# A change to a kernel

A Trainium2 kernel in raw Bass. Each change is traced through the code before it is run; then its result is given, and at the end why.

## The inputs

From the reference program:

~~~python
D_MODEL = 1024
BATCH = 1
SEQ = 256
DEPTH = 2
REL_BUCKETS = 32
REL_MAX_EXACT = 16
REL_MAX_DIST = 128
ATTN_HEADS = 8
GLA_HEADS = 4
GLA_DK = 64
GLA_DV = 128
GLA_RANK = 16
GLA_TAU = 16.0
GLA_CHUNK = 64
SWA_HEADS = ATTN_HEADS
SWA_KV_HEADS = 2
SWA_DH = 64
SWA_WINDOW = 128
MOBA_HEADS = ATTN_HEADS
MOBA_KV_HEADS = 2
MOBA_DH = 128
MOBA_BLOCK = 256
MOBA_TOPK = 3
MOBA_Q_CHUNK = 32
EPS = 1e-6
A_WIDTH = GLA_HEADS * GLA_DV
B_WIDTH = SWA_HEADS * SWA_DH
C_WIDTH = MOBA_HEADS * MOBA_DH
EVEN_WIDTH = A_WIDTH + B_WIDTH
EVEN_SPLITS = (GLA_HEADS * GLA_DK, GLA_HEADS * GLA_DK, A_WIDTH, GLA_RANK, A_WIDTH,
               B_WIDTH, SWA_KV_HEADS * SWA_DH, SWA_KV_HEADS * SWA_DH, B_WIDTH)
EVEN_COLS = 2832
ODD_SPLITS = (C_WIDTH, MOBA_KV_HEADS * MOBA_DH, MOBA_KV_HEADS * MOBA_DH, C_WIDTH)
ODD_COLS = 2560
N_EVEN = (DEPTH + 1) // 2
N_ODD = DEPTH // 2
PLE_DIM = 256
N_EVEN_2 = (DEPTH + 1) // 2
N_ODD_2 = DEPTH // 2
DA_HEADS = 4
DA_HEAD_DIM = 64
ROPE_THETA = 500000.0
def setup_inputs(seed=0):
    out = dict(first_inputs(seed))
    for name, value in second_inputs(seed + 1).items():
        if name != "x":
            out[name + "_2"] = value
    for name, value in third_inputs(seed + 2).items():
        if name != "x":
            out[name + "_3"] = value
    return out
def setup_inputs(seed=0):
    import zlib
    import numpy as np
    out = dict(_drawn_inputs(seed))
    spreads = {}
    factors = {'c_ln_b_2': 2.748,
     'attn_norm_g_3': 2.7,
     'mla_q_norm_g_3': 8.0,
     'mla_kv_norm_g_3': 8.0,
     'ffn_norm_g_3': 4.087,
     'final_norm_g_3': 2.979}
    for name, (base, spread) in spreads.items():
        noise = np.random.default_rng([zlib.crc32(name.encode()), seed]).standard_normal(out[name].shape)
        drawn = base * np.exp(spread * noise) if base else spread * noise
        out[name] = jnp.asarray(drawn.astype(out[name].dtype))
    for name, factor in factors.items():
        out[name] = (out[name] * factor).astype(out[name].dtype)
    return out
~~~

## The kernel

This version passes the check below. Parts that the changes do not touch are left out, as marked.

~~~python
import concourse.bass as bass
from concourse import mybir
F32 = mybir.dt.float32
F32R = mybir.dt.float32r
I32 = mybir.dt.int32
U32 = mybir.dt.uint32
ALU = mybir.AluOpType
ACT = mybir.ActivationFunctionType
AX_X = mybir.AxisListType.X
ENG = mybir.EngineType
ds = bass.ds
P = 128
D = 1024
KT = D // P
SEQ = 256
NT = SEQ // P
META = 16
# ... lines 18 to 32 left out
TWO = (P, P)
# ... lines 34 to 45 left out
    at, table = 0, {}
# ... lines 47 to 50 left out
COLS, N_COLS = layout(
    ("norm0", 8), ("norm1", 8), ("mix0", 8), ("mix1", 8), ("ffn0", 8), ("ffn1", 8), ("ple0", 8), ("ple1", 8),
# ... lines 53 to 79 left out
    def step(self, ins):
        self.tell(ins, self.own)
# ... lines 82 to 98 left out
SIGNALS = (
# ... lines 100 to 103 left out
    "ke_made kept inverted inverse_out pair_scaled ki_copied ki_turned kr_copied kr_turned kv_added left line_stored logged masked masked_l "
    "meta_parts meta_turned mixed meta_cleared mla_roped normed ones_set pair_used out_stored outed p_loaded params parts_high parts_low "
# ... lines 106 to 109 left out
class Kernel:
    def __init__(self, nc, args, out):
# ... lines 112 to 115 left out
        self.high = buf("high", [P, RING, CHUNK], F32R)
        self.low = buf("low", [P, RING, CHUNK], F32R)
# ... lines 118 to 121 left out
        self.xT = (buf("xT_high", [P, KT, KEYS3], F32R), buf("xT_low", [P, KT, KEYS3], F32R))
# ... lines 123 to 127 left out
        self.mixT = tuple(nc.alloc_sbuf_tensor_at(f"mixT_{name}", [P, 4, SEQ], F32R, offset=mix_at + 16 * SEQ * n)
                          for n, name in enumerate(("high", "low")))
        work_at = nc.sbuf_base
        self.work = buf("work", [P, WORK])
# ... lines 132 to 137 left out
        self.ps = nc.alloc_psum_tensor("ps", [P, 8, 512], F32)
# ... lines 139 to 149 left out
        at, width = CONSTS[name]
        return self.consts[0:rows, at:at + width]
    def col(self, name, k):
        return self.col_set(name)[:, k:k + 1]
    def col_set(self, name):
        at, width = COLS[name]
        return self.const("cols")[:, at:at + width]
    def row(self, name):
        at, width = ROWS[name]
# ... lines 159 to 173 left out
def stream_part(k, flow, first, last, offset):
# ... lines 175 to 182 left out
    n, end = first - offset, last - offset
# ... lines 184 to 188 left out
        with k.nc.Fori(0, turns, engines=(ENG.SP,)) as r:
# ... lines 190 to 194 left out
def split_high(A, k, flow, c, i=0, halves=(0, 1)):
# ... lines 196 to 202 left out
def split_low(V, k, flow, c, i=0, halves=(0, 1)):
    slot = c % RING
    for half in halves:
        cols = slice(half * HALF, (half + 1) * HALF)
        V.e.wait_ge(flow.high_made, i * (2 * RING) + (2 * c + half + 1))
        V.e.tensor_tensor(k.low[:, slot, cols], k.ring[:, slot, cols], k.high[:, slot, cols].bitcast(F32),
                          ALU.subtract).then_inc(flow.split, 1)
def wait_split(T, flow, c, i=0):
    T.e.wait_ge(flow.split, i * (2 * RING) + (2 * c + 2))
def weights(k, c, lo, n):
    slot = c % RING
    return k.high[:, slot, lo:lo + n], k.low[:, slot, lo:lo + n]
def times(T, out, x, w, start, stop, **more):
    T.e.matmul(out, x[0], w[0], start=start, stop=False, **more)
    T.e.matmul(out, x[0], w[1], start=False, stop=False, **more)
    return T.e.matmul(out, x[1], w[0], start=False, stop=stop, **more)
def high_times(T, out, x, w, start, **more):
    T.e.matmul(out, x[0], w[0], start=start, stop=False, **more)
    T.e.matmul(out, x[0], w[1], start=False, stop=False, **more)
def low_times(T, out, x, w, stop, **more):
    return T.e.matmul(out, x[1], w[0], start=False, stop=stop, **more)
def wait_high(T, k, short=0):
    T.e.wait_ge(k.s["parts_high"], T.passed[k.s["parts_low"].num] - short)
def wait_low(T, k, short=0):
    T.e.wait_ge(k.s["parts_low"], T.passed[k.s["parts_low"].num] - short)
def split_high_next(A, k, c, halves=(0, 1)):
    if c < k.n_chunks + A.again:
        split_high(A, k, k.main, c, 0, halves)
def split_low_next(V, k, c, halves=(0, 1)):
# ... lines 232 to 234 left out
    step = 2 if sum(tiles) <= 256 else 1
    return [range(k0, min(k0 + step, k_tiles)) for k0 in range(0, k_tiles, step)]
def turn_pe(T, k, src, tiles, k_tiles, freed="parts_low", at=0):
    width = sum(tiles)
    banks = turn_banks(tiles, k_tiles)
    for b, ks in enumerate(banks):
        if b >= 4:
            T.e.wait_ge(*T.next(k.s[freed]))
        for n, kt in enumerate(ks):
            col = n * width
            for t, rows in enumerate(tiles):
                ins = T.e.transpose(k.ps[0:P, at + b % 4, col:col + rows], src(t, rows)[:, kt * P:(kt + 1) * P],
                                    k.const("ident", rows)[:, 0:rows])
                col += rows
        T.tell(ins, k.s["turned"])
    T.next(k.s[freed], min(4, len(banks)))
def gain_of(k, gain, kt):
    if gain in ("first", "third"):
        at = 8 * ("first", "third").index(gain) + kt
        return k.both_gains[:, at:at + 1]
    return 1.0 if gain is None else k.col(gain, kt)
def turn_act(A, k, tiles, k_tiles, high, gain=None, at=0, k0=0):
    width = sum(tiles)
    for b, ks in enumerate(turn_banks(tiles, k_tiles)):
        A.e.wait_ge(*A.next(k.s["turned"]))
        for n, kt in enumerate(ks):
            g = gain_of(k, gain, k0 + kt)
            ins = A.e.activation(high[:, kt, 0:width], k.ps[:, at + b % 4, n * width:(n + 1) * width], ACT.Copy,
                                 scale=g)
        A.tell(ins, k.s["parts_high"])
def turn_dve(V, k, tiles, k_tiles, dst, gain=None, at=0, k0=0):
    width = sum(tiles)
    high, low = dst
    for b, ks in enumerate(turn_banks(tiles, k_tiles)):
        V.e.wait_ge(*V.next(k.s["parts_high"]))
        for n, kt in enumerate(ks):
            g = gain_of(k, gain, k0 + kt)
            ins = V.e.scalar_tensor_tensor(low[:, kt, 0:width], k.ps[:, at + b % 4, n * width:(n + 1) * width], g,
                                           high[:, kt, 0:width].bitcast(F32), ALU.mult, ALU.subtract)
# ... lines 274 to 278 left out
def newton(V, k, out, var, scratch, done=None):
# ... lines 280 to 301 left out
        kt = 2 * b + n
        ins = T.e.transpose(k.ps[:, 4 + b, (n * NT + t) * P:(n * NT + t + 1) * P], k.h[:, t, kt * P:(kt + 1) * P],
                            k.const("ident"))
    return ins
def turn_pair(T, k, b, turned="turned"):
    turn_columns(T, k, b, 0)
    T.tell(turn_columns(T, k, b, 1), k.s[turned])
def turn_first(T, k, turned="turned"):
    turn_pair(T, k, 0, turned)
    turn_pair(T, k, 1, turned)
def turn_last(T, k, t, turned="turned"):
    for b in (2, 3):
        ins = turn_columns(T, k, b, t)
        if t == NT - 1:
            T.tell(ins, k.s[turned])
def turn_first_dve(V, k, gain):
    turn_dve(V, k, TWO, 4, k.xT, gain, at=4)
def turn_last_dve(V, k, gain):
    turn_dve(V, k, TWO, 4, tuple(part[:, 4:8, :] for part in k.xT), gain, at=6, k0=4)
def first_products(T, k, sem, bank):
    c = T.chunk
    high, low = k.xT
    parts = k.s["parts_low"]
    def terms(t, kt):
        x = (high[:, kt, t * P:(t + 1) * P], low[:, kt, t * P:(t + 1) * P])
        return T, k.ps[:, bank, t * CW:(t + 1) * CW], x, weights(k, c, kt * CW, CW)
    def high_products(t, kts):
        for kt in kts:
            high_times(*terms(t, kt), t == 0 and kt == 0, skip_group_check=True)
    def low_products(t, kts):
        for kt in kts:
# ... lines 333 to 345 left out
    high_products(1, range(4))
    low_products(1, range(4))
    wait_split(T, k.main, c)
    for b in range(2):
        T.next(parts)
        wait_high(T, k)
        for t in range(NT):
            high_products(t, range(4 + 2 * b, 6 + 2 * b))
        wait_low(T, k)
        for t in range(NT):
            ins = low_products(t, range(4 + 2 * b, 6 + 2 * b))
    return ins
def unread_products(T, k, n):
    zeros = Even(k).attT[:, 0, 0, :]
    for _ in range(n):
        T.e.matmul(k.ps[:, 1, 0:P], zeros, zeros, start=True, stop=True)
def start_pe(T, k):
    c, (high, low) = T.chunk, k.xT
    halves, tiles = (range(4), range(4, 6), range(6, 8)), range(NT)
    def terms(t, kt):
        x = (high[:, kt, t * P:(t + 1) * P], low[:, kt, t * P:(t + 1) * P])
        return T, k.ps[:, 0, t * CW:(t + 1) * CW], x, weights(k, c, kt * CW, CW)
    T.e.wait_ge(k.s["cleared"], 1)
    unread_products(T, k, 7)
    T.e.wait_ge(k.s["x_first"], 32)
    turn_first(T, k)
    unread_products(T, k, 6)
    T.e.wait_ge(k.s["x_last"], 16)
    turn_pair(T, k, 2)
    turn_pair(T, k, 3)
    T.next(k.s["parts_low"])
    for n, kts in enumerate(halves):
        T.next(k.s["parts_low"])
        if n == 0:
            T.e.wait_ge(k.main.split, 2 * c + 1)
        wait_high(T, k)
        if n == 1:
            wait_split(T, k.main, c)
        for t in tiles:
            for kt in kts:
                high_times(*terms(t, kt), t == 0 and kt == 0, skip_group_check=True)
        wait_low(T, k)
        for t in tiles:
            for kt in kts:
                ins = low_times(*terms(t, kt), kt == KT - 1, skip_group_check=True)
# ... lines 391 to 433 stand in the diff
    split_low(V, k, k.main, 1)
    scale_h_dve(V, k)
def first_chunk_pe(T, k):
    T.tell(first_products(T, k, k.s["added"], 0), k.main.used)
    T.chunk += 1
def first_pairs_pe(T, k, tiles):
    c = T.chunk
    high, low = k.xT
    wait_split(T, k.main, c)
    T.e.wait_ge(k.s["evac"], T.next(k.s["evac"], N_OUT)[1] - 1)
    def terms(t, kt):
        x = (high[:, kt, t * P:(t + 1) * P], low[:, kt, t * P:(t + 1) * P])
        return T, k.ps[:, 0, t * CW:(t + 1) * CW], x, weights(k, c, kt * CW, CW)
    for b in range(4):
        T.next(k.s["parts_low"])
        wait_high(T, k)
        for t in range(NT):
            if (b, t) == (1, 1):
                T.e.wait_ge(*T.next(k.s["prod_out"]))
                turn_pair(T, k, 3)
            for kt in (2 * b, 2 * b + 1):
                high_times(*terms(t, kt), t == 0 and kt == 0, skip_group_check=True)
        wait_low(T, k)
        for t in range(NT):
            for kt in (2 * b, 2 * b + 1):
                ins = low_times(*terms(t, kt), kt == KT - 1, skip_group_check=True)
    if len(tiles) > NT:
        T.e.wait_ge(*T.next(k.s["meta_parts"]))
        ins = meta_products_pe(T, k, c, range(KT))
    T.tell(ins, k.main.used)
    T.chunk += 1
def square_act(A, k, half):
    cols = slice(half * 512, (half + 1) * 512)
    for t in range(NT):
        ins = A.e.activation(k.work[:, SCR + t * 512:SCR + (t + 1) * 512], k.h[:, t, cols], ACT.Square,
                             accum_out=squares_of(k, 0)[:, 2 * half + t:2 * half + t + 1])
    return ins
def last_square_act(A, k, t):
    A.e.wait_ge(*A.next(k.s["ffn_added"]))
    A.step(A.e.activation(k.work[:, SCR + t * 512:SCR + (t + 1) * 512], k.h[:, t, 512:1024], ACT.Square,
                          accum_out=squares_of(k, 0)[:, 2 + t:3 + t]))
    A.join()
    A.tell(A.e.activation(scale_of(k)[:, t:t + 1], squares_of(k, 0)[:, 2 + t:3 + t], ACT.Sqrt, scale=1.0 / D,
                          bias=first_scale_of(k)[:, t:t + 1]), k.s["root"])
def last_scale_dve(V, k, t):
# ... lines 479 to 501 left out
def deferred_act(A, k, gain, sem, first, last, twice=False):
    turn_act(A, k, TWO, 4, k.xT[0], gain, at=4)
    A.e.wait_ge(sem, A.passed.get(sem.num, 0) + first)
    A.step(square_act(A, k, 0))
    preload(A, k, ACT.Sqrt)
    turn_act(A, k, TWO, 4, k.xT[0][:, 4:8, :], gain, at=6, k0=4)
    A.e.wait_ge(*A.next(sem, last))
    A.join()
    A.tell(square_act(A, k, 1), k.s["squared"])
# ... lines 511 to 526 left out
def scale_twice_dve(V, k, ahead=None):
# ... lines 528 to 530 left out
        ins = V.e.tensor_tensor(gained[:, t, :], k.h[:, t, :], k.wide[:, 0, :], ALU.mult)
# ... lines 532 to 550 left out
    at = WIDE_ROWS.index(name)
# ... lines 552 to 572 left out
    for kt in kts:
# ... lines 574 to 576 left out
        ins = T.e.matmul(k.ps[0:META, 2, 0:CW], k.metaT[:, kt, 0:META], w[1], start=False, stop=(kt == KT - 1),
                         skip_group_check=True)
    return ins
def meta_sum_dve(V, k, n, mat, width=CW):
# ... lines 581 to 585 left out
    for kt in range(KT):
        ins = T.e.transpose(k.ps[:, 7, kt * META:(kt + 1) * META], meta_of(k)[:, kt * P:(kt + 1) * P],
                            k.const("ident", META)[:, 0:META])
    T.tell(ins, k.s["meta_turned"])
def meta_parts_dve(V, k):
    scaled_rows = k.work[:, 6144 + D:6144 + D + KT * META].rearrange("p (k m) -> p k m", k=KT)
    high, low = k.metaT[:, :, 0:META], k.metaT[:, :, 2 * META:3 * META]
# ... lines 593 to 599 left out
    V.tell(V.e.tensor_tensor(low, scaled_rows, high.bitcast(F32), ALU.subtract), k.s["meta_parts"])
def units_signalled(u):
    return 2 * FG + FG * (u - 1) if u else 0
class Round:
    def __init__(self, k, c0, u0, n, i=0):
        par = n % 2
        self.n, self.i, self.e, self.first, self.last = n, i, n // FG, n % FG == 0, n % FG == FG - 1
# ... lines 607 to 629 left out
def dense_pe(T, k, u):
    high, low = k.xT
# ... lines 632 to 634 left out
    def products(f, c, m, kts):
        for kt in kts:
            ins = times(T, k.ps[:, 4 + f, m * SEQ:(m + 1) * SEQ], weights(k, c, kt * CW + m * P, P),
                        (high[:, kt, 0:SEQ], low[:, kt, 0:SEQ]), m == 0 and kt == 0, kt == KT - 1,
# ... lines 639 to 641 left out
        for kt in kts:
# ... lines 643 to 645 left out
    def low_products(m, kts):
        for kt in kts:
            out, w = k.ps[:, 4, m * SEQ:(m + 1) * SEQ], weights(k, c0, kt * CW + m * P, P)
            ins = T.e.matmul(out, w[0], low[:, kt, 0:SEQ], start=False, stop=(kt == KT - 1), skip_group_check=True)
# ... lines 650 to 700 left out
        ins = T.e.matmul(k.ps[:, 6, t * P:(t + 1) * P], k.const("tril")[:, P - 1:P].to_broadcast([P, P]),
                         scale_rows(k)[1][:, t, :], start=True, stop=True)
# ... lines 703 to 721 left out
        T.tell(sums(1, t, 0, c, stop=True), k.s["ffn_made"])
    sums(0, 0, 1, c)
    T.tell(sums(1, 0, 1, c, stop=True), k.s["ffn_made"])
# ... lines 725 to 732 left out
def skip_split(A, k, flow, c, i=0):
    if type(i) is not int or c < k.n_chunks + A.again:
        split_high(A, k, flow, c, i)
def skip_split_low(V, k, flow, c, i=0):
    if type(i) is not int or c < k.n_chunks + V.again:
        split_low(V, k, flow, c, i)
def dense_act(A, k, u):
    flow, c0 = k.main, A.chunk
    places, sums, (high, low) = hidden_of(k)
# ... lines 742 to 744 left out
    def parts(f, i, last=False):
        A.e.wait_ge(flow.acted, i * 2 + (units_signalled(u) + f + 1))
        if last and f == 0:
            A.e.wait_ge(*A.next(k.s["units_read"]))
        else:
            A.e.wait_ge(flow.used, i * RING + (c0 + 1 + last))
# ... lines 751 to 768 left out
def dense_dve(V, k, u):
    flow, c0 = k.main, V.chunk
    places, sums, (high, low) = hidden_of(k)
    spread, diagonal = scale_rows(k)
    def scale(f, i, c):
# ... lines 774 to 778 left out
    def parts(f, i):
        V.e.wait_ge(flow.act_high, i * 2 + (units_signalled(u) + f + 1))
        V.e.tensor_tensor(low[:, f, :], places[:, f, :], high[:, f, :].bitcast(F32), ALU.subtract).then_inc(
# ... lines 782 to 784 left out
        ins = V.e.tensor_scalar(diagonal[:, t, :], k.const("ident"), scale_of(k)[:, t:t + 1], None, ALU.mult)
# ... lines 786 to 790 left out
    scale(0, 0, c0)
    gate(0, 0)
    skip_split_low(V, k, flow, c0 + 1 + AHEAD)
    with k.nc.Fori(0, FG - 1, engines=(ENG.DVE,)) as i:
        scale(1, i, c0 + 1)
# ... lines 796 to 799 left out
        scale(0, i + 1, c0 - 1)
# ... lines 801 to 803 left out
    scale(1, FG - 1, c0)
# ... lines 805 to 877 left out
class Steps:
    def __init__(self, heads, keys, q, kk, values, blocks, scale, bias, out, dv, score, prob, outs, meta=None,
# ... lines 880 to 883 left out
        self.scale, self.bias, self.out, self.dv, self.sink, self.gate = scale, bias, out, dv, sink, gate
        self.score, self.prob, self.outs, self.meta = score, prob, outs, meta
        self.at, self.all = (0, keys[0]), sum(keys)
# ... lines 887 to 902 left out
    def whole(self, t):
        return [col for col, rows in self.blocks if rows == P][:t + 1]
# ... lines 905 to 913 left out
        bank, at = self.outs[h % 2]
# ... lines 915 to 926 left out
def turn_probs_pe(T, k, a, h):
    bank, at = a.prob[h % 2]
    n = 0
    for t in range(NT):
        for col in a.whole(t):
            ins = T.e.transpose(k.ps[:, bank, at + n * P:at + (n + 1) * P], a.logits_of(k, h, t)[:, col:col + P],
# ... lines 933 to 938 left out
def step_pe(T, k, a, s):
    scores_pe(T, k, a, s)
    h = s - 2
    if h >= 0:
# ... lines 943 to 946 left out
        for t in range(NT):
            out = a.got(k, h)[:, t * a.dv:(t + 1) * a.dv]
            last = len(a.blocks) - NT + t
            for b in range(last + 1):
                left, n = k.probT[:, h % 2, n, :], n + 1
                ins = T.e.matmul(out, left, a.values(h, b), start=(b == 0), stop=(b == last))
# ... lines 953 to 977 left out
        ins = T.e.transpose(a.pair_sums(k, p)[:, t * P:(t + 1) * P], a.inverse[:, t, :], k.const("ident"))
# ... lines 979 to 997 left out
        ins = A.e.activation(L, L, ACT.Exp, bias=nmax[:, s, t:t + 1], accum_out=total[:, s, t:t + 1])
# ... lines 999 to 1003 left out
    bank, at = a.prob[h % 2]
# ... lines 1005 to 1007 left out
    ins = A.e.copy(k.probT[:, h % 2, 0:3, :].rearrange("p b w -> p (b w)"), k.ps[:, bank, at:at + 3 * P])
    if a.meta is not None:
        ins = A.e.copy(k.probM[0:META, h % 2, :, :].rearrange("p b w -> p (b w)"), a.meta_rows(k))
# ... lines 1011 to 1042 left out
def pair_dve(V, k, a, s):
# ... lines 1044 to 1047 left out
    V.tell(V.e.tensor_tensor(a.turned[1][:, p, :], a.pair_rows(p), a.turned[0][:, p, :].bitcast(F32), ALU.subtract),
           k.s["parts_low"])
def mask_dve(V, k, a, s):
# ... lines 1051 to 1056 left out
    V.tell(V.e.scalar_tensor_tensor(a.logits(k, s), a.scores(k, s), a.scale, a.bias(s), ALU.mult, ALU.add),
# ... lines 1058 to 1062 left out
        ins = V.e.tensor_reduce(nmax[:, s, t:t + 1], a.row_of(k, s, t), AX_X, ALU.max, negate=True)
# ... lines 1064 to 1077 left out
        ins = V.e.tensor_tensor(a.out(h), got, total[:, h, :].unsqueeze(2).to_broadcast([P, NT, a.dv]), ALU.mult)
# ... lines 1079 to 1083 left out
def sinks_pool(G, k):
    a = Even(k).swa(k)
    G.e.wait_ge(k.s["params"], 128)
# ... lines 1087 to 1091 left out
def set_up_sync(k):
# ... lines 1093 to 1104 left out
    sp.dma_start(k.small[:, 200:202].bitcast(I32), a["positions"]).then_inc(s["params"], 16)
    sp.dma_start(k.rows[:, :], a["rows"].to_broadcast([P, N_ROWS])).then_inc(s["params"], 16)
    sp.dma_start(e.up, a["gla_up"]).then_inc(s["params"], 16)
    sp.dma_start(e.b_up, a["gla_b"].to_broadcast([P, 256])).then_inc(s["params"], 16)
    bucket = k.logit[0:33, :, :, :].rearrange("p a t k -> p a (t k)")
    for kind in range(2):
        sp.dma_start(bucket[:, kind, 0:512], a["buckets"][:, kind * 512:(kind + 1) * 512]).then_inc(s["params"], 16)
    sp.wait_ge(s["masked"], 1)
    sp.dma_start(k.small[0:32, 192:200], a["rel_bias"]).then_inc(s["params"], 16)
    sp.dma_start(k.consts[:, FIRST:N_CONST], a["consts"][:, FIRST:N_CONST]).then_inc(s["params"], 16)
# ... lines 1115 to 1127 left out
def bias_vectors_pe(T, k):
    bucket = k.logit[0:33, :, :, :].rearrange("p a t k -> p a (t k)")
    T.e.wait_ge(k.s["params"], 128)
    for kind in range(2):
        ins = T.e.matmul(k.ps[0:8, 6 + kind, 0:BIAS], k.small[0:33, 192:200], bucket[:, kind, 0:BIAS],
                         start=True, stop=True)
    T.tell(ins, k.s["bias_made"])
def bias_vectors_act(A, k):
    A.e.wait_ge(*A.next(k.s["bias_made"]))
    line = k.mix[0:8, 0, 0:2 * BIAS].rearrange("p (b w) -> p b w", b=2)
    A.step(A.e.copy(line, k.ps[0:8, 6:8, 0:BIAS]))
    A.join()
    A.e.dma_start(k.bias_line.rearrange("b (h w) -> h b w", h=8), line).then_inc(k.s["line_stored"], 16)
def bias_rows_act(A, k):
    A.e.wait_ge(k.s["line_stored"], 16)
# ... lines 1143 to 1154 left out
def chunk_pe(T, k, m, tiles, after=None, within=None, bank=None):
    c = T.chunk
    high, low = k.xT
# ... lines 1158 to 1162 left out
    for t, rows in enumerate(tiles):
# ... lines 1164 to 1168 left out
        for kt in range(KT if t < NT else 0):
            if t == 0 and kt == 4 and within is not None:
                within()
            x = (high[:, kt, t * P:t * P + rows], low[:, kt, t * P:t * P + rows])
# ... lines 1173 to 1178 left out
def evac_act(A, k, dst, m, func=None, at=None, r=None, bank=None):
    A.e.wait_ge(k.main.used, A.chunk + 1)
    got = k.ps[:, m % 2 if bank is None else bank, :].rearrange("p (t w) -> p t w", t=NT)
    at = m * CW if at is None else at
    if r is None:
        ins = A.e.activation(dst[:, :, at:at + CW], got, func or ACT.Copy)
    else:
        for t in range(NT):
            ins = A.e.activation(dst[:, t, at:at + CW], got[:, t, :], func or ACT.Copy, scale=r[:, t:t + 1])
    A.tell(ins, k.s["evac"])
    A.chunk += 1
def half_pe(T, k, n, part, fresh=False):
    c, t, bank = T.chunk, n % NT, n % 3
    high, low = k.xT
# ... lines 1193 to 1197 left out
        at = 4 * (n // 4) + kt
# ... lines 1199 to 1202 left out
        for kt in pair:
            high_times(*terms(kt), kt == 0)
        wait_low(T, k, 1 - part)
        for kt in pair:
            ins = low_times(*terms(kt), kt == 3)
    else:
        for kt in pair:
# ... lines 1210 to 1216 left out
def half_dve(V, k, n, banks=None):
# ... lines 1218 to 1225 left out
def last_halves_pe(T, k, router=False, fresh=True):
    added = k.s["added"]
    for n in (4, 5, 6):
        for part in range(2):
# ... lines 1230 to 1236 left out
    for part in range(2):
        half_pe(T, k, 7, part)
def last_halves_dve(V, k, c, gain, banks=None):
# ... lines 1240 to 1243 left out
    turn_first_dve(V, k, gain)
# ... lines 1245 to 1304 left out
            lambda n: bias[:, head(n), :], lambda n: k.mix[:, :, 512 + head(n) * 64:512 + (head(n) + 1) * 64], 64,
            (6, 7), ((3, 0), (4, 0)), ((3, 384), (4, 384)), sink=lambda n: sinks[:, head(n):head(n) + 1], paired=True)
EVEN_BANKS, SWA_BANKS = (2, 3), (5, 2)
EVEN_GATES, EVEN_LAST = {7: 1024, 8: 1280, 9: 1536, 10: 1792}, 5
def even_bank(m):
    return EVEN_LAST if m == 10 else m % 2
def half_scale(k):
    return k.small[:, 56:58]
def gate_chunk_pe(T, k, m, slot):
    c, (high, low) = T.chunk, k.xT
    wait_split(T, k.main, c)
    evac = T.next(k.s["evac"])
    if m < 10:
        T.e.wait_ge(*evac)
        order = [(t, half) for t in range(NT) for half in range(2)]
    else:
        order = [(t, half) for half in range(2) for t in range(NT)]
    for j, (t, half) in enumerate(order):
        for kt in range(4 * half, 4 * half + 4):
            x = (high[:, kt, t * P:(t + 1) * P], low[:, kt, t * P:(t + 1) * P])
            ins = times(T, k.ps[:, even_bank(m), t * CW:(t + 1) * CW], x, weights(k, c, kt * CW, CW),
                        kt == 0 and (t == 0 or m < 10), kt == KT - 1, skip_group_check=True)
        if j == 3:
            T.tell(ins, k.main.used)
        slot(j)
    T.chunk += 1
def tanh_act(A, k, g, m):
    A.e.wait_ge(k.main.used, A.chunk + 1)
    at, got = EVEN_GATES[m], k.ps[:, even_bank(m), :].rearrange("p (t w) -> p t w", t=NT)
    for t in range(NT):
        ins = A.e.activation(g.pr[:, t, at:at + CW], got[:, t, :], ACT.Tanh, scale=half_scale(k)[:, t:t + 1])
    A.tell(ins, k.s["tanh_made"])
    A.sent[k.s["evac"].num] += 1
    A.chunk += 1
def gate_dve(V, k, g, m):
    at, got = EVEN_GATES[m], k.ps[:, even_bank(m), :].rearrange("p (t w) -> p t w", t=NT)
    V.e.wait_ge(*V.next(k.s["tanh_made"]))
    gate = g.pr[:, :, at:at + CW]
    V.e.scalar_tensor_tensor(gate, gate, 1.0, got, ALU.add, ALU.mult).then_inc(k.s["evac"], 1)
def rows_of(h):
    return slice(64 * (h % 2), 64 * (h % 2 + 1))
def down_pe(T, k, g):
    T.e.wait_ge(*T.next(k.s["down_split"]))
    for kt in range(KT):
        w = tuple(part[:, kt, :] for part in g.down_parts)
        ins = times(T, k.ps[0:16, 2, 0:SEQ], w, (k.xT[0][:, kt, 0:SEQ], k.xT[1][:, kt, 0:SEQ]), kt == 0, kt == KT - 1)
    T.tell(ins, k.s["down_made"])
def gate_pe(T, k, g):
    T.e.wait_ge(*T.next(k.s["down_ready"]))
    for t in range(NT):
        ins = T.e.matmul(k.ps[:, 3, t * 256:(t + 1) * 256], g.downT[:, t * P:(t + 1) * P], g.up, start=True, stop=True)
    T.tell(ins, k.s["z_made"])
def sums_pe(T, k, g):
    T.e.wait_ge(*T.next(k.s["gated"]))
    for t in range(NT):
        T.e.matmul(k.ps[:, 4, t * 256:(t + 1) * 256], k.const("tri"), g.g[:, t, :], start=True, stop=True)
        T.e.matmul(k.ps[:, 5, t * 256:(t + 1) * 256], k.const("same"), g.g[:, t, :], start=True, stop=True)
        for pair in range(2):
            ins = T.e.matmul(k.ps[:, 6, (pair * NT + t) * 2:(pair * NT + t) * 2 + 2],
                             g.g[:, t, pair * P:(pair + 1) * P], k.const("half"), start=True, stop=True)
    T.tell(ins, k.s["summed"])
def gla_scores_pe(T, k, g):
    heads_made(T, k)
    T.e.wait_ge(*T.next(k.s["kd_made"]))
    for h in range(4):
        for t in range(NT):
            cols = slice(t * P, (t + 1) * P)
            ins = T.e.matmul(g.out(k, h)[:, cols], g.keT[rows_of(h), h // 2, cols], g.qeT[rows_of(h), h // 2, cols],
                             start=True, stop=True)
    T.tell(ins, k.s["gla_scored"])
    for n in range(3):
        t, lo = n // 2, 64 * (n % 2)
        for h in range(4):
            ins = T.e.matmul(k.ps[rows_of(h), (6, 7, 2)[n], h // 2 * P:(h // 2 + 1) * P],
                             g.kd[lo:lo + 64, t, h * 64:(h + 1) * 64], g.value(t, h)[lo:lo + 64, :],
                             start=True, stop=True)
    T.tell(ins, k.s["kv_added"])
def gla_out_pe(T, k, g):
    T.e.wait_ge(*T.next(k.s["kept"]))
    for h in range(4):
        for t in range(NT):
            T.e.matmul(g.out(k, h)[:, t * P:(t + 1) * P], g.attT[:, h, t, :], g.value(t, h), start=(t == 0 and h < 2),
                       stop=False, skip_group_check=True)
    T.e.wait_ge(*T.next(k.s["states"]))
    for pair, blocks in ((0, (2, 3)), (1, (2, 3)), (0, (1,)), (1, (1,))):
        for n in blocks:
            t, lo = n // 2, 64 * (n % 2)
            for h in (2 * pair, 2 * pair + 1):
                ins = T.e.matmul(g.out(k, h)[lo:lo + 64, t * P:(t + 1) * P],
                                 g.qeT[rows_of(h), pair, n * 64:(n + 1) * 64],
                                 g.state[rows_of(h), n - 1, pair * P:(pair + 1) * P], start=False, stop=True,
                                 skip_group_check=True)
    T.tell(ins, k.s["gla_made"])
def even_pe(T, k):
    g = Even(k)
# ... lines 1400 to 1410 stand in the diff
    chunk_pe(T, k, 2, TWO, after2)
    chunk_pe(T, k, 3, TWO)
    def after4(t):
        if t == 0:
            T.e.wait_ge(*T.next(k.s["ke_made"]))
            Jobs(T, k, g.jobs, EVEN_BANKS).pe(T, k, range(2))
    chunk_pe(T, k, 4, TWO, after4)
    def after5(t):
        if t == 0:
            T.e.wait_ge(*T.next(k.s["cleared"]))
            gla_scores_pe(T, k, g)
    chunk_pe(T, k, 5, TWO, after5)
    def after6(t):
        if t == 1:
            gla_out_pe(T, k, g)
    chunk_pe(T, k, 6, TWO, after6)
    jobs = Jobs(T, k, g.swa_jobs, SWA_BANKS)
    def after7(j):
        if j == 1:
            T.e.wait_ge(*T.next(k.s["copied"]))
            T.e.wait_ge(k.s["evac"], T.passed[k.s["evac"].num] + 1)
            jobs.pe(T, k, range(2))
        if j == 3:
            heads_made_first(T, k, jobs, 2)
            step_pe(T, k, a, 0)
    gate_chunk_pe(T, k, 7, after7)
    def after8(j):
        if j == 0:
            jobs.pe(T, k, range(2, 3))
        else:
            step_pe(T, k, a, j)
    gate_chunk_pe(T, k, 8, after8)
    heads_made(T, k)
    gate_chunk_pe(T, k, 9, lambda j: step_pe(T, k, a, 4 + j))
    def after10(j):
        if j < 2:
            step_pe(T, k, a, 8 + j)
        if j == 2:
            T.e.wait_ge(*T.next(k.s["gla_done"]))
            T.e.wait_ge(k.s["evac"], T.passed[k.s["evac"].num] + 1)
            turn_pe(T, k, k.mix_tile, TWO, 4, at=1)
    gate_chunk_pe(T, k, 10, after10)
    for n in range(8):
        half_pe(T, k, n // 2, n % 2, n < 2)
        if n == 4:
            T.e.wait_ge(*T.next(k.s["evac"], 2))
            T.e.wait_ge(*T.next(k.s["swa_gated"]))
            turn_pe(T, k, lambda t, rows: k.mix[:, t, 512:1024], TWO, 4, at=5)
    last_halves_pe(T, k)
def even_act(A, k):
    g, s = Even(k), k.s
    a, r = g.swa(k), scale_of(k)
    split_high_next(A, k, 2)
    scaled(A, k)
# ... lines 1465 to 1471 stand in the diff
    A.join()
    A.step(A.e.activation(g.t1, g.t1, ACT.Exp, scale=-1.0))
# ... lines 1474 to 1479 stand in the diff
    evac_act(A, k, g.pr, 2, r=r)
    A.e.wait_ge(*A.next(s["summed"]))
    A.e.copy(g.t3, g.b)
    A.e.activation(g.t1, g.b, ACT.Exp)
    A.e.activation(g.t2, g.b, ACT.Exp, scale=-1.0)
    A.tell(A.e.activation(g.decay, k.ps[:, 6, 0:8], ACT.Exp), s["exps"])
    split_high_next(A, k, 5)
    A.e.wait_ge(*A.next(s["left"]))
    A.tell(A.e.activation(g.t3, g.t3, ACT.Exp), s["ends"])
    evac_act(A, k, g.pr, 3, r=r)
    load_bias_act(A, k, 1)
    jobs_act(A, k, g.jobs, EVEN_BANKS, range(2))
    split_high_next(A, k, 6)
    evac_act(A, k, g.pr, 4, at=2048, r=r)
    split_high_next(A, k, 7)
    evac_act(A, k, g.pr, 5, at=2304, r=r)
    split_high_next(A, k, 8)
    evac_act(A, k, g.pr, 6, at=2560, r=r)
    split_high_next(A, k, 9)
    preload(A, k, ACT.Sqrt)
    A.e.wait_ge(*A.next(s["gla_made"]))
    for b in range(2):
        ins = A.e.copy(k.mix[:, :, 0:512].rearrange("p t (h u e) -> p t h u e", h=2, u=2)[:, :, :, b, :],
                       k.ps[:, 4 + b, :].rearrange("p (h t e) -> p t h e", h=2, t=NT))
    A.tell(ins, s["copied"])
    jobs_act(A, k, g.swa_jobs, SWA_BANKS, range(3))
    head_rms_act(A, k, 4)
    A.join()
    preload(A, k, ACT.Exp)
    tanh_act(A, k, g, 7)
    split_high_next(A, k, 10)
    exp_act(A, k, a, 0)
    for n in range(1, 10):
        spread_act(A, k, a, n)
        exp_act(A, k, a, n)
        if n == 3:
            tanh_act(A, k, g, 8)
        if n in (3, 4):
            split_high_next(A, k, 11, (n - 3,))
        if n == 7:
            tanh_act(A, k, g, 9)
        if n in (7, 8):
            split_high_next(A, k, 12, (n - 7,))
    turn_act(A, k, TWO, 4, k.xT[0], at=1)
    tanh_act(A, k, g, 10)
# ... lines 1525 to 1527 left out
    turn_act(A, k, TWO, 4, k.xT[0][:, 4:8, :], at=5)
# ... lines 1529 to 1531 left out
def even_dve(V, k):
    g, ps, s = Even(k), k.ps, k.s
# ... lines 1534 to 1541 left out
        ins = V.e.scalar_tensor_tensor(g.t2[:, t, :], g.z[:, t, :], scale_of(k)[:, t:t + 1], g.b_up, ALU.mult, ALU.add)
# ... lines 1543 to 1547 left out
    V.step(V.e.tensor_tensor(g.g, g.g, g.t1, ALU.subtract))
# ... lines 1549 to 1555 left out
    V.tell(V.e.tensor_tensor(g.t3, g.b_last, g.t3, ALU.subtract), s["left"])
# ... lines 1557 to 1566 left out
        ins = V.e.copy_predicated(g.attT[:, h], mask, g.out(k, h).rearrange("p (t c) -> p t c", t=NT))
# ... lines 1568 to 1608 left out
    V.chunk = 11
# ... lines 1610 to 1626 left out
    turn_dve(V, k, TWO, 4, k.xT, at=1)
# ... lines 1628 to 1684 left out
        chunk_pe(T, k, m, TWO, lambda t, m=m: after(m, t), lambda m=m: turn_heads(m))
# ... lines 1686 to 1706 left out
def odd_act(A, k):
# ... lines 1708 to 1714 left out
        evac_act(A, k, o.pr, m, ACT.Silu, r=r)
# ... lines 1716 to 1718 left out
        evac_act(A, k, o.pr, m, r=r)
    split_high_next(A, k, c0 + 8)
    jobs_act(A, k, o.jobs, (2,), range(1))
    evac_act(A, k, o.pr, 6, r=r)
# ... lines 1723 to 1728 left out
        evac_act(A, k, o.pr, m, r=r)
# ... lines 1730 to 1732 left out
    turn_act(A, k, TWO, 4, k.xT[0])
# ... lines 1734 to 1742 left out
    turn_act(A, k, TWO, 4, k.xT[0][:, 4:8, :], at=3)
# ... lines 1744 to 1759 left out
        for part in range(2):
# ... lines 1761 to 1767 left out
    V.chunk = c0 + 10
# ... lines 1769 to 1802 left out
def angles_pool(G, k):
    pos = k.small[:, 202:204]
    ang, turns, part = (k.wide[:, 1, at:at + 16].rearrange("p (t f) -> p t f", t=NT) for at in (832, 880, 896))
    out = angles_of(k)[0]
    G.e.wait_ge(k.s["params"], 128)
# ... lines 1808 to 1812 left out
    for c, shift in ((0, 0.25), (1, 0.0)):
# ... lines 1814 to 1819 left out
        G.step(G.e.tensor_scalar(turns, turns, big, None, ALU.subtract))
# ... lines 1821 to 1828 left out
        ins = G.e.tensor_scalar(o, o, -3.1415925, None, ALU.max)
# ... lines 1830 to 1837 left out
def weight_dve(V, k):
    lam = k.row("lambda").rearrange("p (a b d) -> p a b d", a=2, b=2)
    prod = k.wide[:, 1, 0:128].rearrange("p (a d) -> p a d", a=2)
    V.e.wait_ge(k.s["params"], 128)
# ... lines 1842 to 1844 left out
def weighed_dve(V, k):
    sm = k.small
    V.e.wait_ge(*V.next(k.s["exped"]))
    V.step(V.e.tensor_tensor(sm[:, 206:207], sm[:, 205:206], sm[:, 204:205], ALU.subtract))
    V.join()
    V.step(V.e.tensor_scalar(sm[:, 206:207], sm[:, 206:207], 0.8 - 0.6, None, ALU.subtract))
def rope(X, x1, x2, cos, sin, scratch):
# ... lines 1852 to 1864 left out
    X.step(X.e.tensor_tensor(x1, x1, tb, ALU.subtract))
# ... lines 1866 to 1868 left out
    at = 6144
# ... lines 1870 to 1909 left out
        chunk_pe(T, k, n, TWO, bank=2 if n == 2 else None)
# ... lines 1911 to 1923 left out
        chunk_pe(T, k, n, TWO, lambda t, n=n: step_pe(T, k, a, 2 * (n - 5) + t))
# ... lines 1925 to 1931 left out
    turn_pe(T, k, k.mix_tile, TWO, 4, at=5)
# ... lines 1933 to 1935 left out
        for part in range(2):
            half_pe(T, k, n, part, n == 0)
    T.e.wait_ge(*T.next(k.s["conv_low"]))
    last_halves_pe(T, k, fresh=False)
def mixer_act(A, k):
# ... lines 1941 to 1949 left out
        evac_act(A, k, m.pr, n, r=r, bank=2 if n == 2 else None)
# ... lines 1951 to 1953 left out
    evac_act(A, k, m.pr, 4, r=r)
# ... lines 1955 to 1965 left out
    turn_act(A, k, TWO, 4, k.xT[0], at=5)
# ... lines 1967 to 1975 left out
def mixer_dve(V, k):
# ... lines 1977 to 2012 left out
    def add_tap(tap):
        for h in range(4):
            o = cT[:, h, :]
            if tap == 0:
                V.step(V.e.tensor_scalar(o, zT[:, h, 0:SEQ], k.col("conv", h), None, ALU.mult))
            else:
                V.step(V.e.scalar_tensor_tensor(o, zT[:, h, tap:tap + SEQ], k.col("conv", 4 * tap + h), o, ALU.mult,
# ... lines 2020 to 2034 left out
    V.tell(V.e.tensor_tensor(k.xT[1][:, 4:8, 0:SEQ], cT, k.xT[0][:, 4:8, 0:SEQ].bitcast(F32), ALU.subtract),
# ... lines 2036 to 2048 left out
def ple_gate_pe(T, k, m):
    c = T.chunk
    high, low = k.xT
    wait_split(T, k.main, c)
    for t in range(NT):
        for kt in range(KT):
            x = (high[:, kt, t * P:(t + 1) * P], low[:, kt, t * P:(t + 1) * P])
# ... lines 2056 to 2058 left out
def ple_last_gate_pe(T, k):
    c = T.chunk
    high, low = k.xT
    wait_split(T, k.main, c)
    for b in range(4):
        for t in range(NT):
            for kt in (2 * b, 2 * b + 1):
                x = (high[:, kt, t * P:(t + 1) * P], low[:, kt, t * P:(t + 1) * P])
# ... lines 2067 to 2098 left out
def ple_act(A, k, gain, twice=False):
    p_tm, pT, gate, tmp = ple_of(k)
    c0 = A.chunk
    def sigmoid(m):
        A.e.wait_ge(k.main.used, A.chunk + 1)
        for t in range(NT):
            ins = A.e.activation(gate[:, t, m * CW:(m + 1) * CW], k.ps[:, m, t * CW:(t + 1) * CW], ACT.Sigmoid,
                                 scale=scale_of(k)[:, t:t + 1])
        A.tell(ins, k.s["evac"])
        A.chunk += 1
    def pair(b):
        A.e.wait_ge(*A.next(k.s["turned"]))
        for n in range(2):
            kt = 2 * b + n
            ins = A.e.activation(k.xT[0][:, kt, 0:SEQ], k.ps[:, 4 + b, n * SEQ:(n + 1) * SEQ], ACT.Copy,
                                 scale=gain_of(k, gain, kt))
# ... lines 2115 to 2118 left out
    turn_act(A, k, TWO, 2, pT[0], at=2)
# ... lines 2120 to 2127 left out
    A.step(square_act(A, k, 0))
# ... lines 2129 to 2137 left out
    A.tell(square_act(A, k, 1), k.s["squared"])
# ... lines 2139 to 2141 left out
def ple_dve(V, k, gain):
# ... lines 2143 to 2156 left out
    def pair(b):
        V.e.wait_ge(*V.next(k.s["parts_high"]))
        for n in range(2):
            kt = 2 * b + n
            ins = V.e.scalar_tensor_tensor(k.xT[1][:, kt, 0:SEQ], k.ps[:, 4 + b, n * SEQ:(n + 1) * SEQ],
                                           gain_of(k, gain, kt), k.xT[0][:, kt, 0:SEQ].bitcast(F32),
                                           ALU.mult, ALU.subtract)
# ... lines 2164 to 2211 left out
def spatial_act(A, k):
# ... lines 2213 to 2245 left out
    turn_act(A, k, TWO, 4, k.xT[0], at=2)
    split_high_next(A, k, c0 + 10)
    turn_act(A, k, TWO, 4, k.xT[0][:, 4:8, :], at=4)
# ... lines 2249 to 2251 left out
def spatial_dve(V, k):
# ... lines 2253 to 2282 left out
    def groups(pair):
        V.e.wait_ge(*V.next(k.s["gated_mm"]))
        V.e.wait_ge(k.s["evac"], evac + 5 + pair)
        for g in (2 * pair, 2 * pair + 1):
            cols = slice(g * P, (g + 1) * P)
            ins = V.e.scalar_tensor_tensor(k.mix[:, :, cols], group_out(k, g).rearrange("p (t c) -> p t c", t=NT),
                                           k.col("bs", g), z[:, :, cols], ALU.add, ALU.mult)
# ... lines 2290 to 2329 left out
def router_operand_act(A, k, half):
    xs = Route(k).xs
    A.e.wait_ge(k.s["heads_turned"], A.next(k.s["heads_turned"], 2)[1] - 1)
    for n in range(2):
        kt = 4 * half + n
        ins = A.e.activation(xs[:, kt, :], k.ps[:, 4 + 2 * half, n * SEQ:(n + 1) * SEQ], ACT.Copy,
                             scale=k.col("ffn1", kt))
    A.tell(ins, k.s["xs_act"])
def router_operand_dve(V, k, half):
    xs = Route(k).xs
    V.e.wait_ge(*V.next(k.s["heads_turned"], 2))
    for n in range(2):
        kt = 4 * half + 2 + n
        ins = V.e.tensor_scalar(xs[:, kt, :], k.ps[:, 5 + 2 * half, n * SEQ:(n + 1) * SEQ], k.col("ffn1", kt), None,
# ... lines 2344 to 2378 left out
def route_act(A, k):
# ... lines 2380 to 2383 left out
    A.step(square_act(A, k, 0))
# ... lines 2385 to 2388 left out
    A.tell(square_act(A, k, 1), s["squared"])
    root_act(A, k, scale_of(k))
    scaled(A, k)
    for t in range(NT):
        ins = A.e.activation(k.mix[:, t, :], k.h[:, t, :], ACT.Copy, scale=scale_of(k)[:, t:t + 1])
# ... lines 2394 to 2398 left out
def route_dve(V, k):
# ... lines 2400 to 2420 left out
    V.step(V.e.tensor_tensor(d, r.top[:, :, 1], r.top[:, :, 0], ALU.subtract))
# ... lines 2422 to 2429 left out
    V.step(V.e.tensor_scalar(r.place, r.place, 1.0, None, ALU.subtract))
# ... lines 2431 to 2445 left out
    V.tell(V.e.tensor_scalar(r.place2, r.place, float(SLOTS), None, ALU.subtract), s["routed"])
# ... lines 2447 to 2489 left out
def moe_pe(T, k, flow, c0, u0, read=None):
# ... lines 2491 to 2539 left out
    def down(g, c, i, last=False):
# ... lines 2541 to 2543 left out
        if last:
            order.sort(key=lambda at: at[1])
        for f, half in order:
            ins = times(T, ps[:, 2 * (g.e % 2) + half, :], tuple(part[:, f * P:(f + 1) * P] for part in g.parts),
                        weights(k, c, f * D + half * 512, 512), g.first and f == 0, g.last and f == 1,
                        skip_group_check=True)
            if last and (f, half) == (1, 0):
# ... lines 2551 to 2595 left out
    for e in SUMMED:
# ... lines 2597 to 2606 left out
        if e == SUMMED[0]:
            down(Round(k, c0, u0, NEXP * FG - 1), c0 + MOE_CHUNKS - 1, 0, last=True)
    return more
def moe_act(A, k, flow, c0, u0, read=None):
    m, ps, more = Moe(k), k.ps, None
    def high(u, bank, n):
        A.e.wait_ge(*A.next(flow.product))
        for kt in range(4 * n, 4 * n + 4):
            ins = A.e.activation(slot_tokens(k, u)[0][:, kt, :], ps[:, bank, (kt % 4) * P:(kt % 4 + 1) * P], ACT.Copy,
                                 scale=k.col("ffn1", kt))
        A.tell(ins, flow.part_high)
    def gates(n):
# ... lines 2619 to 2621 left out
        A.tell(A.e.activation(k.work[:, SCR:SCR + SEQ], ps[:, n % 2, 0:SEQ], ACT.Copy, accum_out=m.gate[:, n:n + 1]),
               flow.gates_made)
    def rows(e, src, half):
        A.tell(A.e.activation(out_parts(k, e, half)[0], by_half(src, half), ACT.Copy, scale=m.gate[:, e:e + 1]),
# ... lines 2626 to 2676 left out
def moe_dve(V, k, flow, c0, u0, gates, place, read=None):
# ... lines 2678 to 2686 left out
    def low(u, bank, n):
        V.e.wait_ge(*V.next(flow.part_high))
        for kt in range(4 * n, 4 * n + 4):
            ins = V.e.scalar_tensor_tensor(slot_tokens(k, u)[1][:, kt, :], ps[:, bank, (kt % 4) * P:(kt % 4 + 1) * P],
                                           k.col("ffn1", kt), slot_tokens(k, u)[0][:, kt, :].bitcast(F32),
                                           ALU.mult, ALU.subtract)
        V.tell(ins, flow.part_low)
    def rows(e, src):
        for half in range(2):
            high, low_part = out_parts(k, e, half)
            V.e.wait_ge(*V.next(flow.part_high))
            V.tell(V.e.scalar_tensor_tensor(low_part, by_half(src, half), m.gate[:, e:e + 1], high.bitcast(F32),
                                            ALU.mult, ALU.subtract), flow.part_low)
    def ranks():
        r = Route(k)
        V.step(V.e.tensor_scalar(r.place_in, r.slot, float(SLOTS if V.again else 0), None, ALU.subtract))
# ... lines 2703 to 2727 left out
    def parts(g):
        V.e.wait_ge(flow.act_high, g.count())
        V.e.tensor_tensor(g.parts[1], g.turned, g.parts[0].bitcast(F32), ALU.subtract).then_inc(flow.act_low, 1)
    def beside(e, r):
        late = e == 0 and not V.again
        if r == rows_round(late) + 1 and e < NEXP - 1:
            low((e + 1) % 2, 3 - 2 * (e % 2), 1)
# ... lines 2735 to 2744 left out
    def beside_sums(e, r):
        if r == rows_round(e == 0 and not V.again) and e < NEXP - 1:
            low((e + 1) % 2, 2 - 2 * (e % 2), 0)
# ... lines 2748 to 2759 left out
    low(0, 2, 0)
    low(0, 3, 1)
# ... lines 2762 to 2815 left out
def after_experts_dve(V, k):
    moe_add_dve(V, k, 1 if V.again else 0)
    V.tell(V.e.memset(k.small[0:1, 222:223], 0.0), k.s["experts_left"])
    turn_first_dve(V, k, "ple1")
# ... lines 2820 to 2845 left out
def block2_dve(V, k):
# ... lines 2847 to 2852 left out
    turn_first_dve(V, k, "ple0")
# ... lines 2854 to 2923 left out
def evac3_act(A, k, b3, m, mat=None, width=CW):
    A.e.wait_ge(k.main.used, A.chunk + 1)
    for t in range(NT):
        ins = A.e.activation(b3.pr[:, t, m * CW:(m + 1) * CW], k.ps[:, m % 2, t * CW:(t + 1) * CW], ACT.Copy,
                             scale=scale_of(k)[:, t:t + 1])
# ... lines 2929 to 2943 left out
def index_act(A, k, b3, heads):
    for h in heads:
# ... lines 2946 to 2948 left out
        A.tell(A.e.activation(b3.relu[h % 2], k.ps[:, INDEX_BANKS[h % 3], 0:sum(b3.keys)], ACT.Relu,
                              scale=64 ** -0.5), k.s["relu_made"])
# ... lines 2951 to 3089 left out
def between_pe(T, k, b3, mla, dsa):
    c, evac = T.chunk, k.s["evac"]
    high, low = k.xT
    def products(t, rows, kts):
        out = k.ps[0:rows, 1, t * CW:(t + 1) * CW]
        for kt in kts:
            x = (high[:, kt, t * P:t * P + rows], low[:, kt, t * P:t * P + rows])
# ... lines 3097 to 3197 left out
def block3_act(A, k):
# ... lines 3199 to 3210 left out
    turn_act(A, k, THREE, 1, b3.ckvT[0], "kv3", at=3)
# ... lines 3212 to 3218 left out
    turn_act(A, k, TWO, 2, b3.cqT[0], "q3", at=1)
# ... lines 3220 to 3242 left out
    def step(s):
        inverse_act(A, k, mla, s)
        exp_act(A, k, mla, s)
        spread_act(A, k, mla, s)
        pair_act(A, k, mla, s)
# ... lines 3248 to 3267 left out
    for t in range(NT):
        ins = A.e.activation(b3.pr[:, t, 9 * CW:10 * CW], k.ps[:, 1, t * CW:(t + 1) * CW], ACT.Copy,
                             scale=scale_of(k)[:, t:t + 1])
# ... lines 3271 to 3299 left out
    A.tell(square_act(A, k, 0), k.s["squared"])
# ... lines 3301 to 3305 left out
    A.step(A.e.activation(k.h[:, 0, :], gained_of(k)[:, 0, :], ACT.Copy, scale=scale_of(k)[:, 0:1]))
# ... lines 3307 to 3665 left out
def small_arrays(w):
# ... lines 3667 to 3671 left out
    for name, a in (("norm0", w["norm_gain"][0]), ("norm1", w["norm_gain"][1]), ("mix0", w["ln_mix_2"][0]),
# ... lines 3673 to 3716 left out
~~~

## The check

Each version is built for the chip and then run in the instruction-level simulator with its race detector on. The run must end, and the outputs must be finite and agree with the reference within bounds. A version can fail by a data race, a semaphore race, a deadlock, NaN or inf, wrong values, a read of memory that it has not written, or a refusal by the build. The simulator fills memory that was never written with NaN and refuses most reads of bytes that still belong to an earlier tile.

## Change 1, to the kernel above

~~~diff
--- before.py
+++ after.py
@@ -391,43 +391,45 @@
     T.tell(ins, k.main.used)
     T.chunk += 1
 def start_act(A, k):
-    turn_act(A, k, TWO, 4, k.xT[0], "norm0", at=4)
+    first_bank_act(A, k, 0)
     split_high(A, k, k.main, A.chunk, halves=(0,))
-    A.step(square_act(A, k, 0))
-    last = k.xT[0][:, 4:8, :]
-    last_bank_act(A, k, last, 0)
+    first_bank_act(A, k, 1)
+    first_bank_act(A, k, 2)
     split_high(A, k, k.main, A.chunk, halves=(1,))
-    last_bank_act(A, k, last, 1)
+    first_bank_act(A, k, 3)
     A.e.wait_ge(k.s["down_loaded"], 16)
     A.tell(A.e.copy(k.smallT[0][:, 0:128], Even(k).down), k.s["down_high"])
     split_high(A, k, k.main, A.chunk + 1)
+    A.step(square_act(A, k, 0))
     A.e.wait_ge(k.s["x_last"], 16)
     A.join()
     A.tell(square_act(A, k, 1), k.s["squared"])
     roots_act(A, k, False)
-def last_bank_act(A, k, high, b):
+def first_bank_act(A, k, b):
     A.e.wait_ge(*A.next(k.s["turned"]))
     for n in range(2):
-        ins = A.e.activation(high[:, 2 * b + n, :][:, 0:SEQ], k.ps[:, 6 + b, n * SEQ:(n + 1) * SEQ], ACT.Copy,
-                             scale=k.col("norm0", 4 + 2 * b + n))
+        kt = 2 * b + n
+        ins = A.e.activation(k.xT[0][:, kt, 0:SEQ], k.ps[:, 4 + b, n * SEQ:(n + 1) * SEQ], ACT.Copy,
+                             scale=k.col("norm0", kt))
     A.tell(ins, k.s["parts_high"])
-def last_bank_dve(V, k, b):
-    high, low = (part[:, 4:8, :] for part in k.xT)
+def first_bank_dve(V, k, b):
+    high, low = k.xT
     V.e.wait_ge(*V.next(k.s["parts_high"]))
     for n in range(2):
-        ins = V.e.scalar_tensor_tensor(low[:, 2 * b + n, 0:SEQ], k.ps[:, 6 + b, n * SEQ:(n + 1) * SEQ],
-                                       k.col("norm0", 4 + 2 * b + n), high[:, 2 * b + n, 0:SEQ].bitcast(F32),
-                                       ALU.mult, ALU.subtract)
+        kt = 2 * b + n
+        ins = V.e.scalar_tensor_tensor(low[:, kt, 0:SEQ], k.ps[:, 4 + b, n * SEQ:(n + 1) * SEQ], k.col("norm0", kt),
+                                       high[:, kt, 0:SEQ].bitcast(F32), ALU.mult, ALU.subtract)
     V.tell(ins, k.s["parts_low"])
 def start_dve(V, k):
     g = Even(k)
-    turn_first_dve(V, k, "norm0")
+    first_bank_dve(V, k, 0)
     split_low(V, k, k.main, 0, halves=(0,))
+    first_bank_dve(V, k, 1)
     V.e.tensor_tensor(k.both_gains[:, 0:8], k.col_set("final1"), k.col_set("mix0"), ALU.mult)
     V.step(V.e.tensor_tensor(k.both_gains[:, 8:16], k.col_set("final2"), k.col_set("attn3"), ALU.mult))
-    last_bank_dve(V, k, 0)
+    first_bank_dve(V, k, 2)
     split_low(V, k, k.main, 0, halves=(1,))
-    last_bank_dve(V, k, 1)
+    first_bank_dve(V, k, 3)
     V.e.wait_ge(*V.next(k.s["down_high"]))
     V.tell(V.e.tensor_tensor(k.smallT[1][:, 0:128], g.down, k.smallT[0][:, 0:128].bitcast(F32), ALU.subtract),
            k.s["down_split"])
@@ -1400,11 +1402,11 @@
     a = g.swa(k)
     start_pe(T, k)
     down_pe(T, k, g)
-    bias_vectors_pe(T, k)
     def after1(t):
         if t == 0:
             gate_pe(T, k, g)
     chunk_pe(T, k, 1, TWO, after1)
+    bias_vectors_pe(T, k)
     def after2(t):
         if t == 1:
             sums_pe(T, k, g)
@@ -1465,7 +1467,6 @@
     evac_act(A, k, g.pr, 0, r=r)
     A.e.wait_ge(*A.next(s["down_made"]))
     A.tell(A.e.copy(g.downT, k.ps[0:16, 2, 0:SEQ]), s["down_ready"])
-    bias_vectors_act(A, k)
     split_high_next(A, k, 3)
     A.e.wait_ge(*A.next(s["z_scaled"]))
     A.step(A.e.activation(g.t1, g.t2, ACT.Abs))
@@ -1474,6 +1475,7 @@
     A.join()
     A.tell(A.e.activation(g.t1, g.t1, ACT.Ln, bias=1.0), s["logged"])
     evac_act(A, k, g.pr, 1, r=r)
+    bias_vectors_act(A, k)
     bias_rows_act(A, k)
     split_high_next(A, k, 4)
     preload(A, k, ACT.Exp)
~~~

### Trace

1. The hunks, in order.
 - `start_act`: the two-bank `turn_act` (PSUM banks 4, 5) and the two `last_bank_act` calls (banks 6, 7) become `first_bank_act` for b = 0..3. `split_high` half 0 moves after b=0. `square_act(A, k, 0)` moves after the split of chunk +1.
 - `first_bank_act` / `first_bank_dve`: kt = 2b+n, bank 4+b, column `norm0`[kt], semaphores `turned`, `parts_high`, `parts_low`.
 - `start_dve`: the same regrouping, with `split_low` half 0 between banks 4 and 5.
 - `even_pe`: `bias_vectors_pe` (banks 6, 7; waits `params` 128; tells `bias_made`) moves from before chunk 1 to after it.
 - `even_act`: `bias_vectors_act` (reads banks 6, 7; writes `k.mix`; DMA to `bias_line`) moves from before `split_high_next(3)` to after `evac_act(..., 1)`.

2. Indices of the new helpers. b=0: kt 0, 1, bank 4. b=1: kt 2, 3, bank 5. b=2: kt 4, 5, bank 6, formerly `4 + 2*0 + n`. b=3: kt 6, 7, bank 7. `turn_columns` writes `k.ps[:, 4 + b, ...]` with `kt = 2 * b + n`, columns n*256 to n*256+255. The reads `n * SEQ:(n + 1) * SEQ` match. Operands and engines are those of the old lines. This closes.

3. Counts. `turn_first` tells `turned` twice and the two `turn_pair` calls twice, in total 4. The four `A.next(k.s["turned"])` take them one at a time. `parts_high` reaches 4, consumed by four V waits, and `parts_low` reaches 4. In `start_pe`, n=0 passes 2 of `parts_low` and waits `parts_high` >= 2, n=1 waits 3, n=2 waits 4. All are reached.

4. Does the interleaving form a cycle? ACT: bank 4, half 0, banks 5 and 6, half 1, bank 7. DVE: bank 4, `split_low` half 0 (`high_made` >= 1), banks 5 and 6, half 1 (>= 2), bank 7. PE issues all four pairs before its first `main.split` wait, so ACT does not depend on the products. Each DVE wait is for something ACT issues without waiting for DVE. No cycle. ACT and DVE never share a bank unordered, since DVE enters bank 4+b only after ACT's `parts_high` for that b, and ACT has then moved to another bank.

5. The moved square. Both halves write `k.work[:, SCR:...]`, so half 1 must follow half 0. `A.step(square_act(A, k, 0))`, then `A.join()`, then `square_act(A, k, 1)` keeps that order. Half 0 reads `k.h` columns 0..511, loaded before the `x_first` 32 wait that precedes the first `turned`. `squared` is still told by half 1. This closes.

6. What did `bias_vectors_pe` give the PE besides its products? Its first line of work is `T.e.wait_ge(k.s["params"], 128)`. Before the change it stood ahead of `chunk_pe(T, k, 1, TWO, after1)`, whose `after1` calls `gate_pe` at t=0. `gate_pe` reads `g.up` as its moving operand. `set_up_sync` fills it: `sp.dma_start(e.up, a["gla_up"]).then_inc(s["params"], 16)`. After the change the PE reaches `gate_pe` with only `down_ready` waited there. That comes from ACT after `evac_act(A, k, g.pr, 0, r=r)` and `down_made`. The printed ACT lines on that path wait on `turned`, `down_loaded`, `x_last`, `used` and `down_made`, none of them `params`. `roots_act`, `scaled` and parts of the DVE path are left out, so a `params` wait there could still order the load. On the printed lines the read of `g.up` is no longer ordered after its DMA. The Trainium skill's DMA page says that only the full completion count shows that the data has landed, so issue time on SP is no help.

7. Are banks 6 and 7 safe for the moved products? Their last users are the bank 6 and 7 turns, read by ACT and DVE. `start_pe` waits `parts_high` 4 through `wait_high` and `parts_low` 4 through `wait_low` at n=2, before `bias_vectors_pe`. Entry is clean.

8. Who writes bank 6 next? `sums_pe`, in chunk 2's `after2` at t=1: `k.ps[:, 6, (pair * NT + t) * 2:...+2]`, columns 0 to 7, all partitions. `bias_vectors_act` reads `k.ps[0:8, 6:8, 0:BIAS]`, which includes columns 0..7 of bank 6 on partitions 0..7. Is that copy ordered before the write?
 - The PE wait before it is `T.next(k.s["gated"])`. DVE produces `gated` from `g.g`, whose subtraction of `g.t1` needs ACT's `logged`.
 - Before: ACT ran `A.step(A.e.copy(line, ...))` and `A.join()` ahead of the Ln that tells `logged`. So `gated` implied that the copy had finished.
 - After: ACT runs Ln with `logged`, then `evac_act(..., 1)`, then `bias_vectors_act`. `logged`, and hence `gated`, can be reached with the copy not yet issued.

9. Could another wait supply the edge? Chunk 2 uses bank 0. The evacuation it needs for that bank is chunk 0's, which ACT tells before `bias_vectors_act`; even chunk 1's `evac` is told before the copy. Chunk 2's split needs `split_high_next(A, k, 2)`, at the top of `even_act`. `split_high_next(3)` also precedes `logged`. Only `split_high_next(4)` and later ones lie after the copy, and chunk 2 consumes none of those chunks. The chunk setup lines and DVE lines just before `gated` are left out; a DVE wait for chunk 4's high part there would order it, but nothing printed shows one. `bias_made` runs PE to ACT and no semaphore from the copy returns to PE: the DMA's `line_stored` is waited on by ACT itself.

10. Concretely, the PE issues the bias products, chunk 2's t=0 and t=1, then the sums once `gated` arrives. ACT meanwhile does evac 1 and the copy. The copy may finish first in time, yet no edge requires it. The Trainium skill's PSUM page says that a TensorE write and a ScalarE read of one bank and quadrant at once is a collision, and asks for a semaphore guard by bank. An unordered write over the bytes being read is also a plain read/write race.

11. Deadlock from the moves? ACT's `evac_act` 1 waits for chunk 1's `used`, which PE tells without needing `bias_made`. PE's `gate_pe` needs `down_ready`, which now comes without the bias copy. PE's later sums need `gated`, independent of the bias. No cycle. `bias_rows_act` still follows the line's DMA through `line_stored` 16.

12. Weighing. The regrouped start closes on counts, indices and banks. The moved bias work removes at least two orderings: the `params` wait ahead of `gate_pe`'s read of `g.up`, and the copy of bank 6 ahead of `sums_pe`'s write. The first is earlier in program order but could be covered by unseen waits. The second rests on printed lines for both sides and is the stronger. Both are unordered accesses to the same memory, so the forecast is a data race; stale bias values would be only its consequence.

Verdict before the run: it fails with a data race (chance of passing: 7 in 100).

### Result

The version failed with a data race.

~~~text
RaceCondition: Single-core race (core 0)
READ(work) without proper synchronization with prior op WRITE(work) that updates params to 48, but this READ only waited on params >= 0. The prior op is SDMA packets on HWDGE queue of SP (qSPDynamicHW) engines 0,1,2,3,4,5,6,7,8,9,10,11,12,13,14,15 (#10 on engine 0).
Prior Instruction I-22866 :  SP DMACopy out=[dt.float32@work_set+4608:[[9216, 16], [1, 256]]] in=[dt.float32@in_gla_up_set:[[256, 16], [1, 256]]] queue=qSPDynamicHW mode=Copy oob_is_err=True cce_op=AluOpType.bypass single_packet=False ant_dge_precooked=True  update:S[params]+=16
Current Instruction I-191 :  PE Matmult wait:S[down_ready]>=1 out=[dt.float32@ps_set+1536:[[4096, 128], [1, 256]]] in=[dt.float32@work_set+4608:[[9216, 16], [1, 256]], dt.float32@work_set+4864:[[9216, 16], [1, 128]]] start_tensor_calc=True stop_tensor_calc=True tile_size=(32, 128) tile_position=(0, 0) 
~~~

## Trying a fix

Step 6 found this: the PE matmul I-191 in `gate_pe`, holding only `down_ready` >= 1, reads the `gla_up` bytes whose DMA takes `params` to 48. The unordered bank 6 copy that steps 8 to 10 found before `sums_pe` is mended too, through `line_stored`, which follows that copy.

~~~diff
--- before.py
+++ after.py
@@ -1405,4 +1405,5 @@
     def after1(t):
         if t == 0:
+            T.e.wait_ge(k.s["params"], 128)
             gate_pe(T, k, g)
     chunk_pe(T, k, 1, TWO, after1)
@@ -1410,4 +1411,5 @@
     def after2(t):
         if t == 1:
+            T.e.wait_ge(k.s["line_stored"], 16)
             sums_pe(T, k, g)
     chunk_pe(T, k, 2, TWO, after2)
~~~

The wait for all 128 of `params` restores the edge before `gate_pe`. ACT joins its copy before issuing the DMA behind `line_stored`, so 16 there orders banks 6 and 7 before `sums_pe`. ACT needs only chunk 1 and `bias_made` for it, both earlier on the PE, so no cycle. The main risk is storage in left-out lines: `z_made` now precedes the bias products, so scratch sharing `k.logit` or `k.mix` could still race. Chance of passing: 66 in 100.

The patched version passed the check.

The pass confirms that `params` 128 orders `g.up`'s read: a cure. The `line_stored` wait, untested alone, also waits for the DMA after the copy, more than bank 6 needs. No chip run was made. "ACT needs only chunk 1 and `bias_made`" is false: ACT first waits for `z_scaled`, among others. The fear over `k.logit` and `k.mix` guessed at left-out lines; no race showed.

## Why change 1 failed

The rule is the one from the Trainium skill's DMA page: landed data is shown only by the full completion count. Eight loads share `params`, so 128 is the count that covers every one of them. Before the change, the wait inside `bias_vectors_pe` protected `gate_pe` merely by standing earlier on the PE's queue. A chip has no such order in the failing version either, so the gate could use stale bytes if the load is late; how often is not run.

The trace in hindsight. Step 6 decided it. The result settles its doubt about left-out lines: none ordered the load. Step 12 has no ground for "is the stronger": both pairs have printed accesses, both have left-out lines that could order them, as steps 6 and 9 admit, and the reported pair is step 6's. Its last clause, "stale bias values would be only its consequence", is false too: the reported pair would give the gate a stale `g.up`, and the bank 6 pair could overwrite bias values before they are read. In step 11 the "now" of "now comes without the bias copy" suggests a change that did not happen: `down_ready` was told before `bias_vectors_act` in the old order too. The bank 6 pair of steps 8 to 10 was not reported; the patched version orders it by `line_stored`, but whether the failing version's left-out lines already ordered it is not run.

To carry over. When a helper is moved later on an engine's queue, list each semaphore wait inside it and each join that a later signal implied, and check every read and write that now runs ahead of them.
